# A change to a kernel

A Trainium2 kernel in raw Bass. Each change is traced through the code before it is run; then its result is given, and at the end why.

## The inputs

From the reference program:

~~~python
D_MODEL = 1024
BATCH = 1
SEQ = 1024
DEPTH = 1
DEC_BATCH = 8
DEC_SEQ = 4
PAST_LEN = 8192
PAGE_SIZE = 128
D_MIX = D_MODEL
D_CONV = D_MIX // 2
D_LRU = D_MIX - D_CONV
CONV_GROUPS = 8
LRU_HEADS = 8
LRU_HEAD_DIM = D_LRU // LRU_HEADS
CONV_WIDTH = 31
LRU_CONV_WIDTH = 4
LRU_C = 8.0
D_FF = 2816
D_PLE = 256
D_IN = 2 * D_CONV + 2 * D_LRU
EPS = 1e-6
FFN_RES_WEIGHT = 0.5
kernel_name = "hymba_conformer_rglru_macaron_step"
~~~

The reference program's inputs, by name, type and shape:

~~~text
x_prompt: float32 [1, 1024, 1024]
x_sample: float32 [8, 4, 1024]
cache_conv: float32 [1, 8, 30, 512]
state_lru_conv: float32 [1, 8, 3, 512]
state_lru_h: float32 [1, 8, 512]
p_prompt: float32 [1, 1, 1024, 256]
p_sample: float32 [1, 8, 4, 256]
ffn1_pre_g: float32 [1, 1024]
ffn1_post_g: float32 [1, 1024]
ffn1_w_gu: float32 [1, 1024, 5632]
ffn1_w_down: float32 [1, 2816, 1024]
mix_pre_g: float32 [1, 1024]
mix_post_g: float32 [1, 1024]
w_in: float32 [1, 1024, 2048]
conv_w: float32 [1, 31, 512]
conv_b: float32 [1, 512]
conv_norm_g: float32 [1, 512]
lru_conv_w: float32 [1, 4, 512]
lru_conv_b: float32 [1, 512]
lru_wa: float32 [1, 8, 64, 64]
lru_ba: float32 [1, 512]
lru_wx: float32 [1, 8, 64, 64]
lru_bx: float32 [1, 512]
lru_lambda: float32 [1, 512]
w_out: float32 [1, 1024, 1024]
ffn2_pre_g: float32 [1, 1024]
ffn2_post_g: float32 [1, 1024]
ffn2_w_gu: float32 [1, 1024, 5632]
ffn2_w_down: float32 [1, 2816, 1024]
ple_norm_g: float32 [1, 1024]
ple_w_gate: float32 [1, 1024, 1024]
ple_w_proj: float32 [1, 256, 1024]
ple_post_g: float32 [1, 1024]
~~~

## The kernel

This version passes the check below. Parts that the changes do not touch are left out, as marked.

~~~python
from contextlib import ExitStack
import concourse.bass as bass
from concourse import mybir
F32 = mybir.dt.float32
F32R = mybir.dt.float32r
ALU = mybir.AluOpType
ACT = mybir.ActivationFunctionType
P = 128
D = 1024
KT = D // P
FF = 2816
NJ = 4
# ... lines 13 to 17 left out
C = TOK // NC
# ... lines 19 to 27 left out
G = 2
NI = FF // P // G
# ... lines 30 to 34 left out
STEP = NC * (2 * G + KT)
# ... lines 36 to 44 left out
def out_tiles(c):
    return [2 * (n % 4) + t for n in OUT_UNITS[c] for t in range(2)]
PLE_SEQ = [(c, n) for c in range(NC) for n in OUT_UNITS[c]]
def ring_plan():
    at, n = {}, 0
    def put(*key):
        nonlocal n
        at[key if len(key) > 1 else key[0]] = n
        n += 1
    def put_ple(c, v, ts):
        for t in ts:
            put("ple", c, v % 4, t)
    for c in range(NC):
        for k in range(KT):
            put("xT", c, k)
        if c == 0:
            put("params")
        n += 4
    at["ffn", 0] = n - 4 * NC
    assert n == at["ffn", 0] + 4 * NC
    n = at["ffn", 0] + NI * STEP
    for c in range(NC):
        for t in range(4):
            put("vg", c, t)
    for u in (2, 3, 4, 5):
        for c in range(NC):
            for t in range(2):
                put("in", u, c, t)
    for c in range(NC):
        for t in range(2):
            put("in", 6, c, t)
    put("state")
    for c in range(NC):
        for t in range(2):
            put("in", 7, c, t)
    for c in range(NC):
        for m in out_tiles(c):
            put("wout", c, m)
    at["ffn", 1] = n
    n += NI * STEP
    for u in PLE_SEQ[:2]:
        put_ple(*u, (0, 1))
    for c in range(NC):
        for k in range(PT):
            put("pT", c, k)
# ... lines 90 to 99 stand in the diff
NORMS = ([("pre1", c, KT) for c in range(NC)]
         + [(n, c, KT) for c in range(NC) for n in ("post1", "pre2")]
         + [("conv", c, NJ) for c in range(NC)]
         + [(n, c, KT) for c in range(NC) for n in ("post2", "pre3")]
         + [(n, c, KT) for c in range(NC) for n in ("post3", "pre4")]
         + [("post4", c, KT) for c in range(NC)])
NORM = {(n, c): i for i, (n, c, _) in enumerate(NORMS)}
TILES = [t for _, _, t in NORMS]
BEHIND = [i for i, (n, _, _) in enumerate(NORMS) if not n.startswith("pre")]
# ... lines 109 to 116 stand in the diff
    at, n = {}, 0
    first = NORM["conv", 0]
    def norm(i):
        nonlocal n
        at["norm", i], at["spread", i] = n, n + 1
        n += 2
    for i in CHAIN[:first]:
        norm(i)
    for p, slots in enumerate(PAIR_SLOTS):
# ... lines 126 to 132 left out
    for i in CHAIN[first:]:
        norm(i)
    return at
RING, RING_N = ring_plan()
AUX = aux_plan()
WIDE0 = {"ffn1": 0, "mix": 2 * NI, "ffn2": 2 * NI + 16, "ple": 4 * NI + 16}
N_WIDE = WIDE0["ple"] + 8
def gate_at(f, i, c):
    if isinstance(i, int) and i == 0 and f == 0:
        return RING["ffn", f] + 4 * c - KT * (NC - 1 - c)
    if isinstance(i, int) and i == 0 and c == NC - 1:
        return RING["ffn", f] + (4 + KT) * c
    return RING["ffn", f] + 4 * c
def down_at(f, i, c):
    if isinstance(i, int) and i == 0 and f == 1 and c < NC - 1:
        return RING["ffn", f] + 4 * (NC - 1) + KT * c
    return RING["ffn", f] + 4 * NC + KT * c
EARLY = 5
def gate_tile(f, i, c, t):
    if isinstance(i, int) and (f, i, c) == (1, 0, 2):
        return RING["ffn", f] + 4 * 2 + KT + EARLY + t
    if isinstance(i, int) and i == NI - 1:
        return RING["ffn", f] + ((0, 1, 2, 3), (4, 13, 14, 15), (16, 25, 26, 27))[c][t]
    return gate_at(f, i, c) + t
def down_tile(f, i, c, m):
    if isinstance(i, int) and (f, i, c) == (1, 0, 1) and m >= EARLY:
        return RING["ffn", f] + 4 * 3 + KT + m
    if isinstance(i, int) and i == NI - 1:
        return RING["ffn", f] + (5, 17, 28)[c] + m
# ... lines 162 to 164 left out
def build(nc, a, out):
    ctx = ExitStack()
    with ctx:
# ... lines 168 to 287 left out
        psum_free = sem("psum_free")
# ... lines 289 to 291 left out
        wide_hi = sem("wide_hi")
# ... lines 293 to 391 left out
        def _(sp_eng):
# ... lines 393 to 417 left out
            def store(n):
                c, q = divmod(n, 3)
                w, r0 = min(P, C - P * q), C * c + P * q
                eng.wait_ge(psum_free, RING["yT", c, 2 * q + 1] + 1)
# ... lines 422 to 454 left out
            for g, name in enumerate(("lru_wa", "lru_wx")):
                w = a[name][0].rearrange("(j two) r n -> two r j n", two=2)
                for half in range(2):
                    eng.dma_start(gate_raw[64 * half:64 * half + 64, g, :, 64 * half:64 * half + 64],
                                  w[half]).then_inc(gate_in, 16)
# ... lines 460 to 501 left out
        def _(eng):
# ... lines 503 to 532 left out
            eng.wait_ge(psum_full, RING["ffn", 0] + NI * STEP)
# ... lines 534 to 536 left out
            eng.wait_ge(sq_done, SQ0[NORM["pre2", 2] + 1])
# ... lines 538 to 550 left out
        def _(eng):
            def bank(n, ncols=C):
                if n >= BANKS:
                    eng.wait_ge(psum_free, n - BANKS + 1)
                return ps[:, n % BANKS, 0:ncols]
# ... lines 556 to 564 left out
            def tile_product(dst, s, t, c, mid=None, xs=(x_hi, x_lo)):
                for k in range(KT):
                    wh, wl = wide(s, k, t)
                    mm = passes(dst, wh, wl, xs[0][:, k, cols(c)], xs[1][:, k, cols(c)],
                                k == 0, k == KT - 1)
                    if k == KT - 1:
                        mm.then_inc(psum_full, 1)
                    if mid:
                        mid(k)
# ... lines 574 to 583 left out
            def norm_sum(name, c):
                i = NORM[name, c]
                n = AUX["norm", i]
                eng.wait_ge(add_done, ADD0[i + 1])
                if n >= 2:
                    eng.wait_ge(aux_free, n - 1)
                for q in range(3):
                    t0 = min(P * q, C - P)
                    mm = eng.matmul(ps_aux[:, n % 2, q:q + 1], ssum[:, i % 2, t0:t0 + P],
                                    ones[:, 0:1], start=True, stop=True)
                mm.then_inc(aux_full, 1)
            def norm_spread(name, c):
                i = NORM[name, c]
                n = AUX["spread", i]
                eng.wait_ge(inv_done, POS[i] + 1)
                eng.wait_ge(aux_free, n - 1)
                for q in range(3):
                    w = min(P, C - P * q)
                    mm = eng.matmul(ps_aux[:, n % 2, P * q:P * q + w],
                                    std[:, 4 + q:5 + q].broadcast_to([P, P]), ident[:, P - w:P],
                                    start=True, stop=True)
                mm.then_inc(aux_full, 1)
            def down_products(f, i, c, ms=range(KT), mid=None):
                Q = NI * NC * G * f
                eng.wait_ge(a_lo_done, i * (NC * G) + (Q + 2 * c + 2))
                for m in ms:
                    off = down_tile(f, i, c, m)
                    bank_at(i * STEP, off)
                    dst = ps[:, off % BANKS, 0:C]
                    for t in range(G):
                        sl = slice(t * D + m * P, t * D + m * P + P)
                        mm = passes(dst, wd_hi[:, sl], wd_lo[:, sl], a_hi[:, t, cols(c)],
                                    a_lo[:, t, cols(c)], t == 0, t == G - 1)
                    mm.then_inc(psum_full, 1)
                    if mid:
                        mid(m)
            SPECS = [(0, 0), (0, 1), (1, 0), (1, 1)]
            def gate_products(f, i, c, mid=None, ts=range(4)):
                for t in ts:
                    s, h = SPECS[t]
                    if c == 0 and h == 0:
                        wide_ready(f, i, s)
                    off = gate_tile(f, i, c, t)
                    bank_at(i * STEP, off)
                    tile_product(ps[:, off % BANKS, 0:C], s, h, c, mid and (lambda k: mid(c, t, k)))
            def wide_ready(f, i, s):
                eng.wait_ge(wide_lo, i * 4 + (2 * WIDE0[f"ffn{f + 1}"] + 2 * (s + 1)))
            def down_ready(f, i):
                eng.wait_ge(down_lo, i + (NI * f + 1))
            def ffn_step(f, i):
                for c in range(NC):
                    gate_products(f, i, c)
                down_ready(f, i)
                for c in range(NC):
                    down_products(f, i, c)
            def ffn_first(f, x0, mid):
                for c in range(NC):
                    eng.wait_ge(x_lo_done, x0 + PAIRS * (c + 1))
                    gate_products(f, 0, c, mid=mid)
                    if c == 1:
                        down_ready(f, 0)
                        down_products(f, 0, 0)
                        down_products(f, 0, 1, range(EARLY))
                down_products(f, 0, 1, range(EARLY, KT))
                down_products(f, 0, 2)
            def ffn_last(f, post, pre):
                i = NI - 1
                def in_gates(c, t, k):
                    if (c, t, k) == (1, 1, 4):
# ... lines 653 to 665 stand in the diff
                down_products(f, i, 0)
# ... lines 667 to 675 stand in the diff
                    w = min(P, C - P * q)
                    mm = eng.transpose(dst[:, P * q:P * q + w],
                                       src(3 * c + q)[0:w, k * P:k * P + P], ident[0:w, 0:w])
                mm.then_inc(psum_full, 1)
            eng.wait_ge(const_ready, 4)
            for c in range(NC):
# ... lines 682 to 684 left out
                if c == 0:
                    eng.wait_ge(rows_in, 16 * (len(VECTORS) + 3))
                    dst = bank(RING["params"], 512)
# ... lines 688 to 696 left out
                norm_sum("pre1", c)
# ... lines 698 to 700 left out
                norm_spread("pre1", c)
                start_products(gate_at(0, 0, c) + 3, SPECS[3:], c)
            down_ready(0, 0)
            for c in range(NC):
                down_products(0, 0, c)
            with eng.Fori(1, NI - 1) as i:
                ffn_step(0, i)
            ffn_last(0, "post1", "pre2")
            def vg_group(c, ns, mid=None):
                dsts = [bank(RING["vg", c, n]) for n in ns]
                for k in range(KT):
# ... lines 712 to 719 left out
                    if mid:
                        mid(k)
            def second_norms(k):
                if k == 6:
                    norm_sum("pre2", 1)
                if k == 7:
                    norm_spread("pre2", 1)
# ... lines 727 to 736 stand in the diff
                if n == 2:
                    eng.wait_ge(wide_lo, 2 * (WIDE0["mix"] + 2))
                tile_product(bank(RING["vg", 0, n]), n // 2, n % 2, 0)
            vg_group(1, (0, 1, 2, 3), second_norms)
            vg_group(2, (0, 1))
            vg_group(2, (2, 3), third_norms)
            def lru_gates(x):
                j, c, t = lru_tile(x)
                for g, which in enumerate("ri"):
                    n = AUX[which, x]
                    eng.wait_ge(aux_free, n - 1)
# ... lines 748 to 758 stand in the diff
                j, s = divmod(t, CSLOT)
                n = AUX["conv", t]
                eng.wait_ge(aux_free, n - 1)
                if s == 0:
# ... lines 763 to 765 left out
                for cc in range(CG):
                    dst = ps_aux[:, n % 2, cc * NOUT:cc * NOUT + NOUT]
                    for back in range(2):
                        mm = eng.matmul(dst, toep(t)[:, cc, back, :],
# ... lines 770 to 776 stand in the diff
                if c == 0:
                    eng.wait_ge(wide_lo, 2 * (WIDE0["mix"] + u + 1))
                for t in range(2):
                    tile_product(bank(RING["in", u, c, t]), u % 2, t, c)
# ... lines 781 to 787 left out
            def gelu_hook(n):
                if n % 4 == 3:
                    norm_sum("conv", n // 4)
                if n % 4 == 0 and n:
                    norm_spread("conv", n // 4 - 1)
            in_unit(6, gelu_hook)
# ... lines 794 to 799 left out
            in_unit(7, lambda n: gelu_hook(n + 6))
            def out_unit(c, n):
                v = WIDE0["mix"] + 8 + n
# ... lines 803 to 806 left out
                for t in range(2):
                    at = 2 * OUT_UNITS[c].index(n) + t
                    tile_product(bank(RING["wout", c, 2 * (n % 4) + t]), v % 2, t, c,
                                 lambda k: out_norms(c, at, k), (y_hi, y_lo))
            def out_norms(c, at, k):
                if (c, at, k) == (0, 0, 7):
                    norm_spread("conv", 2)
                if (c, at, k) == (1, 0, 5):
                    norm_sum("post2", 0)
                if (c, at, k) == (1, 1, 4):
                    norm_spread("post2", 0)
                if (c, at, k) == (2, 0, 6):
                    norm_sum("post2", 1)
                if (c, at, k) == (2, 1, 5):
                    norm_spread("post2", 1)
                if (c, at, k) == (2, 3, 2):
                    norm_sum("pre3", 0)
                if (c, at, k) == (2, 4, 2):
                    norm_spread("pre3", 0)
# ... lines 826 to 828 left out
            def first_norms(c, t, k):
                if (c, t, k) == (1, 0, 0):
                    norm_sum("pre3", 1)
                if (c, t, k) == (1, 0, 5):
                    norm_spread("pre3", 1)
# ... lines 834 to 850 left out
            def ple_gates(c, n, mid=None):
# ... lines 852 to 855 left out
                for t in range(2):
                    tile_product(bank(RING["ple", c, n % 4, t]), v % 2, t, c,
                                 mid and (lambda k: mid(t, k)))
            def ple_proj(c, n):
                q = n % 4
                for t in range(2):
                    dst = bank(RING["ple", c, q, 2 + t])
# ... lines 863 to 867 left out
            def ple_unit(s, mid=None):
                ple_gates(*PLE_SEQ[s], mid)
                ple_proj(*PLE_SEQ[s])
            def to_tokens(c):
                for q in range(3):
                    w = min(P, C - P * q)
                    for half in range(2):
                        n = RING["yT", c, 2 * q + half]
                        eng.wait_ge(psum_free, n - BANKS + 1)
                        for k in range(4):
                            kk = 4 * half + k
                            eng.wait_ge(y_fin, PAIRS * c + kk // 2 + 1)
                            mm = eng.transpose(ps[0:w, n % BANKS, k * P:k * P + P],
                                               acc[:, kk, C * c + P * q:C * c + P * q + w],
                                               ident[:, :])
                        mm.then_inc(psum_full, 1)
# ... lines 884 to 890 left out
            ple_unit(2)
            ple_unit(3)
            def fifth(t, k):
                if (t, k) == (0, 3):
                    norm_sum("pre4", 1)
                if (t, k) == (1, 1):
                    norm_spread("pre4", 1)
                if (t, k) == (1, 7):
                    norm_sum("post3", 2)
            def ninth(t, k):
                if (t, k) == (0, 3):
                    norm_sum("pre4", 2)
                if (t, k) == (1, 1):
                    norm_spread("pre4", 2)
                if (t, k) == (1, 6):
                    norm_sum("post4", 0)
            ple_unit(4, fifth)
            ple_unit(5, lambda t, k: (t, k) == (0, 2) and norm_spread("post3", 2))
            ple_unit(6)
# ... lines 910 to 920 stand in the diff
            to_tokens(2)
        @block.scalar
        def _(eng):
# ... lines 924 to 928 left out
            def split_half(v, h, s=None, gain=None, last_use=None):
                if s is None:
                    s, gain = v % 2, wide_gain(v)
                if last_use is None and v >= 2:
                    last_use = wide_last_use(v - 2)
                if last_use is not None and h == 0:
                    eng.wait_ge(psum_full, last_use)
                eng.wait_ge(raw_in[h], v * 16 + 16)
                if gain is None:
                    sl = slice(h * HALF, (h + 1) * HALF)
                    eng.activation(w_hi[s][:, sl], raw[:, sl], ACT.Copy).then_inc(wide_hi, 1)
                    return
                for k in range(4 * h, 4 * h + 4):
                    sl = slice(k * WIDE, (k + 1) * WIDE)
                    ins = eng.activation(w_hi[s][:, sl], raw[:, sl], ACT.Copy, scale=vec(gain, k))
                ins.then_inc(wide_hi, 1)
            def split_wide(v):
                for h in range(2):
                    split_half(v, h)
            def split_down(d, last_use=None):
                if last_use is not None:
                    eng.wait_ge(psum_full, last_use)
                eng.wait_ge(rawd_in, d * 16 + 16)
                eng.activation(wd_hi[:, :], rawd[:, :], ACT.Copy).then_inc(down_hi, 1)
# ... lines 953 to 965 left out
            def root(name, c):
                i = NORM[name, c]
                n = AUX["norm", i]
                eng.wait_ge(aux_full, n + 1)
                if i > 0:
                    eng.wait_ge(inv_done, POS[i])
                eng.activation(std[:, 0:3], ps_aux[:, n % 2, 0:3], ACT.Sqrt,
                               scale=1.0 / (P * TILES[i]), bias=eps_t[:, :]).then_inc(aux_free, 1)
            def spread(name, c):
                i = NORM[name, c]
                n = AUX["spread", i]
                eng.wait_ge(aux_full, n + 1)
                eng.activation(rstd_tile(i), ps_aux[:, n % 2, 0:C], ACT.Copy).then_inc(aux_free, 1)
# ... lines 979 to 996 left out
            def hidden_hi(f, i, c, h):
                R, Q = RING["ffn", f], NI * NC * G * f
                eng.wait_ge(prod_done, NC * G * i + (Q + 2 * c + h + 1))
                if not isinstance(i, int) or i:
                    eng.wait_ge(psum_full, STEP * i + (R - STEP + 4 * NC + KT * (c + 1)))
# ... lines 1002 to 1020 left out
            def halves(f, i):
                def next_half(s, h):
                    V = WIDE0[f"ffn{f + 1}"]
                    if isinstance(i, int) and i == NI - 1:
                        split_half(V + 2 * NI + s, h)
                    else:
                        split_half(i * 2 + (V + 2 + s), h, s, f"ffn{f + 1}_pre_g",
                                   i * STEP + (gate_tile(f, i, 2, 1 + 2 * s) + 1))
                return next_half
            def down_hi_part(f, i):
                split_down(i + NI * f, None if isinstance(i, int) and i == 0
                           else i * STEP + RING["ffn", f])
# ... lines 1033 to 1039 left out
            def post_square(f, post, c, m):
                square(NORM[post, c], m, acc_tile(c, m)[:, 0, :], psum_free,
                       (NI - 1) * STEP + down_tile(f, NI - 1, c, m) + 1)
            def ffn_last(f, post, pre, x0):
                i = NI - 1
                half = halves(f, i)
                def pair(c, q):
                    apply_pair(pre, c, x0, acc_tile, q)
# ... lines 1048 to 1053 left out
                for m in range(KT):
                    post_square(f, post, 0, m)
                root(post, 0)
                if f == 0:
                    eng.wait_ge(taps_out, 16 * 2 * NJ)
                spread(post, 0)
                silu(f, i, 1, 1)
                pair(0, 0)
                hidden_hi(f, i, 1, 0)
                hidden_hi(f, i, 1, 1)
                pair(0, 1)
                silu(f, i, 2, 0)
# ... lines 1066 to 1081 stand in the diff
                for q in range(3):
                    n, r0 = (P, C * c + P * q) if q < 2 else (C - 2 * P, C * c + 2 * P)
                    if c == 2 and q == 2:
                        n = LAST - 2 * P
                        eng.dma_start(x_in8[n:n + NB * DEC, 0, :],
# ... lines 1087 to 1091 left out
            for c in range(NC):
                for k in range(KT):
# ... lines 1094 to 1096 left out
                    square(NORM["pre1", c], k, ps[:, n % BANKS, 0:C])
                if c == 0:
                    eng.wait_ge(half_done, 1)
                    split_wide(0)
                    split_wide(1)
                root("pre1", c)
                spread("pre1", c)
# ... lines 1104 to 1110 left out
            for j in range(NJ):
                for half in range(2):
                    first = rev[:, j, 2 * BLK * half + BLK - 1:2 * BLK * half + BLK]
                    rows_of = bass.AP(tensor=first.tensor, offset=first.offset,
                                      ap=[first.ap[0], [-1, BLK], [1, BLK]])
                    eng.dma_start(toep_dram[P * j:P * j + P, half, :, :], rows_of
# ... lines 1117 to 1119 left out
            ffn_last(0, "post1", "pre2", 0)
# ... lines 1121 to 1129 left out
                eng.wait_ge(psum_free, ring_n + 1)
                eng.activation(glu[:, b, :], glu[:, b, :], ACT.Sigmoid).then_inc(sig_done, 1)
            def glu_batch(c):
                for t in range(2):
# ... lines 1134 to 1140 stand in the diff
            pre2_pair(1, 3)
            for m in range(KT):
                post_square(0, "post1", 2, m)
            root("pre2", 1)
            spread("pre2", 1)
            root("post1", 2)
            spread("post1", 2)
            pre2_pair(2, 0)
# ... lines 1149 to 1158 stand in the diff
            split_wide(WIDE0["mix"] + 3)
            def conv_evict(t):
                j, s = divmod(t, CSLOT)
                n = AUX["conv", t]
# ... lines 1163 to 1170 left out
            split_wide(WIDE0["mix"] + 4)
# ... lines 1172 to 1174 left out
            split_wide(WIDE0["mix"] + 5)
# ... lines 1176 to 1205 left out
            for p, slots in enumerate(PAIR_SLOTS):
# ... lines 1207 to 1210 left out
                if p == NC:
                    split_wide(WIDE0["mix"] + 6)
# ... lines 1213 to 1271 left out
                square(NORM["post2", c], at, oc_tile(c, m)[:, 0, :], psum_free,
                       RING["wout", c, m] + 1)
            def pre3_pair(c, q):
                apply_pair("pre3", c, 3 * PAIRS, oc_tile, q)
# ... lines 1276 to 1303 left out
            for at, m in enumerate(out_tiles(2)):
                oc_copy(2, m)
                if at == 0:
                    root("post2", 1)
                if at == 1:
                    split_wide(OUT0 + 6)
                    spread("post2", 1)
                if at == 2:
                    root("pre3", 0)
                    pre3_pair(1, 0)
                if at == 3:
                    split_wide(OUT0 + 7)
                    spread("pre3", 0)
                if at == 4:
                    pre3_pair(1, 1)
                if at == 5:
                    split_wide(WIDE0["ffn2"])
                    pre3_pair(1, 2)
            split_wide(WIDE0["ffn2"] + 1)
# ... lines 1323 to 1333 left out
            def hook(c, at):
                if (c, at) == (0, "g1"):
                    root("pre3", 1)
                    spread("pre3", 1)
                    down_hi_part(1, 0)
                if (c, at) == (0, "u0"):
                    root("post2", 2)
                if (c, at) == (0, "lo"):
                    spread("post2", 2)
                if (c, at) == (1, "u0"):
                    pre3_pair(2, 0)
                if (c, at) == (1, "lo"):
# ... lines 1346 to 1353 left out
                        first_down(1, m)
                    root("pre3", 2)
                    spread("pre3", 2)
            ffn_step(1, 0, hook)
# ... lines 1358 to 1366 stand in the diff
            def gate_unit(s):
                gates(s)
                next_split(s)
            def next_split(s):
# ... lines 1371 to 1379 stand in the diff
                for q in range(3):
                    w, n = min(P, C - P * q), 3 * c + q
                    if n >= 2:
                        eng.wait_ge(y_out[n % 2], 16 * (n // 2))
                    for half in range(2):
                        k = RING["yT", c, 2 * q + half]
                        eng.wait_ge(psum_full, k + 1)
                        if q + half == 0:
                            eng.wait_ge(psum_free, k)
                        eng.activation(y_stage[0:w, n % 2, 512 * half:512 * half + 512],
# ... lines 1390 to 1402 stand in the diff
            pre4_pair(1, 3)
            gate_unit(3)
            for m in range(KT):
                post_square(1, "post3", 2, m)
            root("pre4", 1)
            spread("pre4", 1)
            gates(4)
            root("post3", 2)
            next_split(4)
            spread("post3", 2)
            for q in range(4):
                pre4_pair(2, q)
                if q < 3:
                    gate_unit(5 + q)
# ... lines 1417 to 1433 stand in the diff
            stage_out(2)
        @block.vector
        def _(eng):
# ... lines 1437 to 1444 left out
            def bank(n):
                eng.wait_ge(psum_full, n + 1)
                return ps[:, n % BANKS, 0:C]
# ... lines 1448 to 1467 left out
            def split_half(v, h):
                for k in range(4 * h, 4 * h + 4):
                    split_tile(v, k)
            def split_wide(v):
                for h in range(2):
                    split_half(v, h)
            def split_down(d):
                eng.wait_ge(down_hi, d + 1)
                eng.tensor_tensor(wd_lo[:, :], rawd[:, :], f32(wd_hi[:, :]), ALU.subtract
                                  ).then_inc(down_lo, 1)
            def add_square(i, m):
                eng.wait_ge(sq_done, SQ0[i] + m + 1)
                if ADD0[i] + m - 1 > 0:
                    eng.wait_ge(add_done, ADD0[i] + m - 1)
                eng.tensor_tensor(ssum[:, i % 2, :], ssum[:, i % 2, :], sq[:, (ADD0[i] + m - 1) % SQ, :],
                                  ALU.add
                                  ).then_inc(add_done, 1)
            def add_squares(name, c):
                i = NORM[name, c]
                for m in range(1, TILES[i]):
                    add_square(i, m)
            def invert(name, c):
                i = NORM[name, c]
                eng.wait_ge(aux_free, AUX["norm", i] + 1)
                if i:
                    eng.wait_ge(aux_full, AUX["spread", CHAIN[POS[i] - 1]] + 1)
                eng.reciprocal(std[:, 4:7], std[:, 0:3]).then_inc(inv_done, 1)
            def rstd(name, c):
                i = NORM[name, c]
                eng.wait_ge(aux_free, AUX["spread", i] + 1)
                return rstd_tile(i)
            def apply_pair(post, c, x0, src, gain, pre, q, mid=None):
# ... lines 1500 to 1511 left out
                eng.tensor_tensor(two, two, f32(x_lo[:, m:m + 2, cols(c)]), ALU.add
                                  ).then_inc(x_new if pre else y_fin, 1)
# ... lines 1514 to 1578 left out
            def down(f, i, c, m):
                off = down_tile(f, i, c, m)
                src = bank_at(i * STEP, off)
                if isinstance(i, int) and i == 0:
                    eng.tensor_copy(acc[:, m, cols(c)], src).then_inc(psum_free, 1)
                    return
                before = down_at(f, None, c) + m - STEP
                eng.wait_ge(psum_free, STEP * i + (before + 1))
                eng.tensor_tensor(acc[:, m, cols(c)], src, acc[:, m, cols(c)], ALU.add
                                  ).then_inc(psum_free, 1)
            def ffn_step(f, i, hook=None):
                for c in range(NC):
                    hidden_chunk(f, i, c, tiles(f, i), hook and (lambda at: hook(c, at)))
                    if c == 0:
                        split_down(i + NI * f)
                down_sums(f, i)
            def down_sums(f, i):
                for c in range(NC):
                    for m in range(KT):
                        down(f, i, c, m)
# ... lines 1599 to 1607 left out
            def ffn_last(f, post, pre, x0):
                i = NI - 1
                def pair(c, q, mid=None):
                    apply_pair(post, c, x0, acc_tile, half_gain(f), pre, q, mid)
# ... lines 1612 to 1623 left out
                split_down(i + NI * f)
# ... lines 1625 to 1629 left out
                for m in range(KT):
                    down(f, i, 0, m)
                    if m > 1:
                        add_square(NORM[post, 0], m - 1)
                add_square(NORM[post, 0], KT - 1)
                take(1, 1)
                invert(post, 0)
                pair(0, 0)
                take(1, 2)
                pair(0, 1, last_up)
                low(1)
                take(2, 0)
                for m in range(KT):
                    down(f, i, 1, m)
                    if m == 2:
                        pair(0, 2)
# ... lines 1646 to 1664 stand in the diff
                        n = RING["pT", c, k]
                        eng.wait_ge(pt_hi, PT * c + k + 1)
                        eng.tensor_tensor(a_lo[:, k, cols(c)], ps[:, n % BANKS, 0:C],
                                          f32(a_hi[:, k, cols(c)]), ALU.subtract
                                          ).then_inc(psum_free, 1)
            def vectors():
# ... lines 1671 to 1680 left out
                for f in range(2):
                    g0 = ROW[f"ffn{f + 1}_post_g"]
# ... lines 1683 to 1707 left out
            for c in range(NC):
                i = NORM["pre1", c]
                for k in range(KT):
# ... lines 1711 to 1716 left out
                    if k:
                        add_square(i, k)
                if c == 0:
                    vectors()
                    split_wide(0)
                    split_wide(1)
                invert("pre1", c)
                hidden_chunk(0, 0, c, tiles(0, 0),
                             lambda at: (c, at) == (2, "g0") and split_down(0))
# ... lines 1726 to 1730 left out
            ffn_last(0, "post1", "pre2", 0)
# ... lines 1732 to 1746 left out
            def value(n, c, j):
                put_g(c, j, bank(n), rstd("pre2", c))
            def glu_gate(n, c, j):
                b = glu_n[0] % 2
                src = bank(n)
                if glu_n[0] >= 2:
                    eng.wait_ge(glu_done, glu_n[0] - 1)
                eng.tensor_tensor(glu[:, b, :], src, rstd("pre2", c), ALU.mult
# ... lines 1755 to 1775 left out
                    glu_mult(2 * c + j, c, j)
            def post1_pair(c, q):
                apply_pair("post1", c, 0, acc_tile, half_gain(0), "pre2", q)
            eng.wait_ge(psum_full, RING["vg", 0, 0] + 1)
# ... lines 1780 to 1786 stand in the diff
            post1_pair(1, 3)
            glu_mults(0)
            for m in range(1, KT):
                add_square(NORM["post1", 2], m)
                if m == 4:
                    invert("pre2", 1)
            values(1)
# ... lines 1794 to 1804 stand in the diff
            eng.wait_ge(psum_full, RING["ffn", 0] + NI * STEP)
            eng.memset(gate_raw[:, :, :, :], 0.0).then_inc(gate_zero, 1)
            def to_blocks(j):
                eng.wait_ge(glu_done, 6 * (j // 2 + 1))
# ... lines 1809 to 1831 left out
            split_wide(WIDE0["mix"] + 3)
# ... lines 1833 to 1837 left out
            split_wide(WIDE0["mix"] + 4)
# ... lines 1839 to 1843 left out
            split_wide(WIDE0["mix"] + 5)
            def lru_front(x):
# ... lines 1846 to 1856 left out
                src = bank(RING["in", 4 + x // 6, c, t])
                r = rstd("pre2", c)
# ... lines 1859 to 1959 left out
                eng.tensor_tensor(ge[:, n % 2, :], src, rstd("pre2", c), ALU.mult
                                  ).then_inc(psum_free, 1)
# ... lines 1962 to 2012 left out
            split_wide(WIDE0["mix"] + 9)
# ... lines 2014 to 2016 left out
            def out_pair(c, q):
                apply_pair("post2", c, 3 * PAIRS, oc_tile, mix_gain, "pre3", q)
            OUT0 = WIDE0["mix"] + 8
            split_wide(OUT0 + 2)
            split_wide(OUT0 + 3)
            add_squares("post2", 0)
            invert("post2", 0)
            out_pair(0, 0)
            split_wide(OUT0 + 4)
            out_pair(0, 1)
            split_wide(OUT0 + 5)
            out_pair(0, 2)
            out_pair(0, 3)
            add_squares("post2", 1)
            invert("post2", 1)
            split_wide(OUT0 + 6)
            out_pair(1, 0)
            invert("pre3", 0)
            split_wide(OUT0 + 7)
            out_pair(1, 1)
            split_wide(WIDE0["ffn2"])
            out_pair(1, 2)
            split_wide(WIDE0["ffn2"] + 1)
            def hook(c, at):
                if (c, at) == (0, "g0"):
                    out_pair(1, 3)
                if (c, at) == (0, "g1"):
                    for m in range(1, KT):
                        add_square(NORM["post2", 2], m)
                        if m == 4:
                            invert("pre3", 1)
                if (c, at) == (0, "u1"):
                    invert("post2", 2)
                if (c, at) == (0, "lo"):
                    split_down(NI)
# ... lines 2052 to 2055 left out
            eng.wait_ge(psum_free, RING["ffn", 1])
            for c in range(NC):
                if c == 2:
                    out_pair(2, 2)
                    out_pair(2, 3)
                    invert("pre3", 2)
                    eng.wait_ge(psum_free, gate_tile(1, 0, 2, 0))
                hidden_chunk(1, 0, c, tiles(1, 0), lambda at: hook(c, at))
            for m in range(EARLY, KT):
                down(1, 0, 1, m)
            for m in range(KT):
                down(1, 0, 2, m)
                tiles(1, 0)(1, m)
# ... lines 2069 to 2077 stand in the diff
            def gated(s):
                c, n = PLE_SEQ[s]
                for t in range(2):
                    src = bank(RING["ple", c, n % 4, 2 + t])
                    eng.wait_ge(gate_sig, 2 * s + t + 1)
                    z = acc[:, 2 * (n % 4) + t, cols(c)]
                    eng.tensor_tensor(z, src, z, ALU.mult).then_inc(psum_free, 1)
            def next_split(s):
                c, n = PLE_SEQ[s]
                if c == 2 and n < 6 or c < 2 and n not in OUT_UNITS[c + 1]:
                    split_wide(WIDE0["ple"] + n + 2)
            def ple_unit(s):
                gates(s)
                gated(s)
                next_split(s)
            def finish(c, q):
# ... lines 2094 to 2106 stand in the diff
            post3_pair(1, 2)
            ple_unit(2)
            post3_pair(1, 3)
            ple_unit(3)
            for m in range(1, KT):
# ... lines 2112 to 2142 stand in the diff
def lru_tile(x):
    u, r = divmod(x, 6)
    c, t = divmod(r, 2)
    return 2 * u + t, c, t
# ... lines 2147 to 2156 left out
def kernel(**inputs):
# ... lines 2158 to 2167 left out
    for i, (name, shape) in enumerate(_OUTS):
# ... lines 2169 to 2172 left out
~~~

## The check

Each version is built for the chip and then run in the instruction-level simulator with its race detector on. The run must end, and the outputs must be finite and agree with the reference within bounds. A version can fail by a data race, a semaphore race, a deadlock, NaN or inf, wrong values, a read of memory that it has not written, or a refusal by the build. The simulator fills memory that was never written with NaN and refuses most reads of bytes that still belong to an earlier tile. The race detector takes semaphore waits and drains, with what follows from them, as order. Queue order serves between TensorE's matmuls and transposes, except in the row-tile case below; on another engine it does not order a compute instruction's write after an earlier compute instruction's read, whatever the distance. It also counts as data races, when nothing orders them, two engines on one PSUM bank and 32-partition quadrant, reads included; two matmuls from different row tiles of one tiling mode into one bank and quadrant; and two Pool instructions in which different Q7 cores both read or both write the same 16 partitions, the cores being counted from each operand's start partition. A wait on an engine's compute instruction covers its earlier compute instructions. Most reads of SBUF or PSUM bytes last written under another tensor's name are refused, padding included.

## Change 1, to the kernel above

~~~diff
--- before.py
+++ after.py
@@ -90,10 +90,13 @@
     for u in PLE_SEQ[:2]:
         put_ple(*u, (2, 3))
     for c, v in PLE_SEQ[2:]:
-        put_ple(c, v, range(4))
-        if c == 2 and v >= 6:
-            for s in range(6):
-                put("yT", v - 6, s)
+        for t in range(4):
+            put_ple(c, v, (t,))
+            if (c, v, t) == (2, 7, 0):
+                for s in range(6):
+                    put("yT", 0, s)
+    for s in range(6):
+        put("yT", 1, s)
     for s in range(6):
         put("yT", 2, s)
     return at, n
@@ -109,8 +112,7 @@
 SQ0 = [sum(TILES[:i]) for i in range(len(TILES) + 1)]
 ADD0 = [sum(t - 1 for t in TILES[:i]) for i in range(len(TILES) + 1)]
 CHAIN = list(range(len(NORMS)))
-for _a, _b in (("pre2", "post1"), ("pre3", "post2"), ("pre4", "post3")):
-    CHAIN[NORM[_a, 0]], CHAIN[NORM[_b, 1]] = NORM[_b, 1], NORM[_a, 0]
+CHAIN[NORM["pre3", 0]], CHAIN[NORM["post2", 1]] = NORM["post2", 1], NORM["pre3", 0]
 POS = {i: n for n, i in enumerate(CHAIN)}
 PAIR_SLOTS = ((0, 1), (2, 3, 4), (5, 6, 7), (8, 9, 10), (11, 12, 13), (14, 15))
 def aux_plan():
@@ -653,13 +655,11 @@
                         norm_sum(post, 0)
                     if (c, t, k) == (1, 2, 1):
                         norm_spread(post, 0)
+                    if (c, t, k) == (2, 3, 4):
+                        norm_sum(pre, 0)
                 def in_downs(m):
-                    if m == 1:
+                    if m == 2:
                         norm_spread(post, 1)
-                    if m == 3:
-                        norm_sum(pre, 0)
-                    if m == 7:
-                        norm_spread(pre, 0)
                 gate_products(f, i, 0)
                 gate_products(f, i, 1, ts=(0,))
                 down_ready(f, i)
@@ -667,9 +667,11 @@
                 gate_products(f, i, 1, in_gates, (1, 2, 3))
                 gate_products(f, i, 2, ts=(0,))
                 down_products(f, i, 1)
-                gate_products(f, i, 2, ts=(1, 2, 3))
+                gate_products(f, i, 2, in_gates, (1, 2, 3))
+                norm_spread(pre, 0)
+                down_products(f, i, 2, (0,))
                 norm_sum(post, 1)
-                down_products(f, i, 2, mid=in_downs)
+                down_products(f, i, 2, range(1, KT), in_downs)
             def to_features(src, n, c, k):
                 dst = bank(n)
                 for q in range(3):
@@ -727,10 +729,8 @@
                     norm_sum("post1", 2)
                     norm_spread("post1", 2)
             def third_norms(k):
-                if k == 2:
+                if k == 4:
                     norm_sum("pre2", 2)
-                if k == 6:
-                    norm_spread("pre2", 2)
             eng.wait_ge(wide_lo, 2 * (WIDE0["mix"] + 1))
             eng.wait_ge(x_lo_done, PAIRS)
             for n in range(4):
@@ -748,11 +748,12 @@
                     passes(ps_aux[:, n % 2, 0:C], gw_hi[:, g, j, :], gw_lo[:, g, j, :],
                            xc_hi[:, x % 2, :], xc_lo[:, x % 2, :], True, True
                            ).then_inc(aux_full, 1)
-            def in_unit(u, behind=None):
+            def in_unit(u, behind=None, mid=None):
                 eng.wait_ge(wide_lo, 2 * (WIDE0["mix"] + u + 1))
                 for c in range(NC):
                     for t in range(2):
-                        tile_product(bank(RING["in", u, c, t]), u % 2, t, c)
+                        tile_product(bank(RING["in", u, c, t]), u % 2, t, c,
+                                     mid and (lambda k: mid(c, t, k)))
                         if behind:
                             behind(2 * c + t)
             def conv_slot(t):
@@ -770,7 +771,7 @@
                                         gt(j)[:, 1 - back:1 - back + NOUT, CG * s + cc],
                                         start=back == 0, stop=back == 1)
                 mm.then_inc(aux_full, 1)
-            in_unit(2)
+            in_unit(2, mid=lambda c, t, k: (c, t, k) == (0, 0, 1) and norm_spread("pre2", 2))
             in_unit(3)
             for p, slots in enumerate(PAIR_SLOTS):
                 u, c = 4 + p // NC, p % NC
@@ -910,11 +911,9 @@
             ple_unit(7)
             ple_unit(8, ninth)
             ple_unit(9, lambda t, k: (t, k) == (0, 3) and norm_spread("post4", 0))
-            norm_sum("post4", 1)
-            ple_unit(10)
-            to_tokens(0)
-            norm_spread("post4", 1)
-            ple_unit(11)
+            tenth = {(0, 2): norm_sum, (1, 2): norm_spread}
+            ple_unit(10, lambda t, k: (t, k) in tenth and tenth[t, k]("post4", 1))
+            ple_unit(11, lambda t, k: (t, k) == (0, 7) and to_tokens(0))
             norm_sum("post4", 2)
             norm_spread("post4", 2)
             to_tokens(1)
@@ -1066,16 +1065,22 @@
                 pair(0, 2)
                 half(0, 0)
                 pair(0, 3)
+                for m in range(3):
+                    post_square(f, post, 1, m)
                 silu(f, i, 2, 1)
-                for m in range(KT):
-                    post_square(f, post, 1, m)
-                root(post, 1)
+                root(pre, 0)
+                post_square(f, post, 1, 3)
                 hidden_hi(f, i, 2, 0)
                 hidden_hi(f, i, 2, 1)
+                for m in range(4, KT):
+                    post_square(f, post, 1, m)
+                spread(pre, 0)
+                half(0, 1)
+                root(post, 1)
                 spread(post, 1)
-                root(pre, 0)
-                half(0, 1)
-                spread(pre, 0)
+                half(1, 0)
+                pair(1, 0)
+                half(1, 1)
                 half(1, 0)
                 half(1, 1)
             for c in range(NC):
@@ -1134,7 +1139,6 @@
                     sigmoid_glu(2 * c + t, RING["vg", c, 2 + t])
             def pre2_pair(c, q):
                 apply_pair("pre2", c, 0, acc_tile, q)
-            pre2_pair(1, 0)
             pre2_pair(1, 1)
             glu_batch(0)
             pre2_pair(1, 2)
@@ -1149,10 +1153,9 @@
             glu_batch(1)
             for q in range(1, 4):
                 pre2_pair(2, q)
+            split_wide(WIDE0["mix"] + 2)
             root("pre2", 2)
-            split_half(WIDE0["mix"] + 2, 0)
             spread("pre2", 2)
-            split_half(WIDE0["mix"] + 2, 1)
             glu_batch(2)
             eng.wait_ge(gate_in, 64)
             eng.activation(gw_hi[:, :, :, :], gate_raw[:, :, :, :], ACT.Copy).then_inc(gw_hi_done, 1)
@@ -1358,9 +1361,9 @@
             with eng.Fori(1, NI - 1) as i:
                 ffn_step(1, i)
             ffn_last(1, "post3", "pre4", 6 * PAIRS)
-            def gates(s):
+            def gates(s, ts=(0, 1)):
                 c, n = PLE_SEQ[s]
-                for t in range(2):
+                for t in ts:
                     eng.wait_ge(psum_free, RING["ple", c, n % 4, t] + 1)
                     z = acc[:, 2 * (n % 4) + t, cols(c)]
                     eng.activation(z, z, ACT.Sigmoid).then_inc(gate_sig, 1)
@@ -1371,9 +1374,10 @@
                 c, n = PLE_SEQ[s]
                 if c == 2 and n < 6 or c < 2 and n not in OUT_UNITS[c + 1]:
                     split_wide(WIDE0["ple"] + n + 2)
-            def z_squares(c):
+            def z_squares(c, ms=range(KT)):
                 i = NORM["post4", c]
-                for b, m in enumerate(out_tiles(c)):
+                for b in ms:
+                    m = out_tiles(c)[b]
                     square(i, b, acc[:, m, cols(c)], psum_free,
                            RING["ple", c, m // 2, 2 + m % 2] + 1)
             def stage_out(c):
@@ -1390,13 +1394,12 @@
                                        ps[0:w, k % BANKS, :], ACT.Copy).then_inc(psum_free, 1)
             def pre4_pair(c, q):
                 apply_pair("pre4", c, 6 * PAIRS, acc_tile, q)
+            split_down(2 * NI, RING["ffn", 1] + NI * STEP)
             gates(0)
-            pre4_pair(1, 0)
+            pre4_pair(1, 1)
             next_split(0)
-            split_down(2 * NI, RING["ffn", 1] + NI * STEP)
             gates(1)
             p_to_features()
-            pre4_pair(1, 1)
             next_split(1)
             pre4_pair(1, 2)
             gate_unit(2)
@@ -1417,17 +1420,20 @@
             z_squares(0)
             root("pre4", 2)
             spread("pre4", 2)
-            gate_unit(8)
+            gates(8)
             root("post4", 0)
+            next_split(8)
             spread("post4", 0)
             z_squares(1)
             gate_unit(9)
             root("post4", 1)
+            spread("post4", 1)
             gate_unit(10)
+            z_squares(2, range(6))
+            gates(11, (0,))
             stage_out(0)
-            spread("post4", 1)
-            gate_unit(11)
-            z_squares(2)
+            gates(11, (1,))
+            z_squares(2, (6, 7))
             root("post4", 2)
             spread("post4", 2)
             stage_out(1)
@@ -1646,19 +1652,30 @@
                     if m == 5:
                         pair(0, 3)
                 take(2, 1)
-                add_squares(post, 1)
+                add_square(NORM[post, 1], 1)
+                add_square(NORM[post, 1], 2)
                 take(2, 2)
                 take(2, 3)
+                invert(pre, 0)
                 close(2)
+                add_square(NORM[post, 1], 3)
+                add_square(NORM[post, 1], 4)
                 low(2)
-                invert(post, 1)
+                for m in (5, 6, 7):
+                    add_square(NORM[post, 1], m)
                 for k in range(KT):
                     tiles(f, i)(0, k)
-                invert(pre, 0)
-                for m in range(KT):
+                    if k == 3:
+                        invert(post, 1)
+                for m in range(3):
+                    down(f, i, 2, m)
+                pair(1, 0)
+                for m in range(3, 6):
                     down(f, i, 2, m)
                 for k in range(KT):
                     tiles(f, i)(1, k)
+                for m in (6, 7):
+                    down(f, i, 2, m)
             def p_to_features():
                 for c in range(NC):
                     for k in range(PT):
@@ -1780,7 +1797,6 @@
             eng.memset(gsrc[0][:, SEQ:], 0.0)
             eng.memset(gsrc[1][:, SEQ:], 0.0)
             values(0)
-            post1_pair(1, 0)
             post1_pair(1, 1)
             glu_gates(0)
             post1_pair(1, 2)
@@ -1794,11 +1810,12 @@
             glu_gates(1)
             invert("post1", 2)
             post1_pair(2, 0)
+            post1_pair(2, 1)
             glu_mults(1)
-            for q in range(1, 4):
-                post1_pair(2, q)
+            post1_pair(2, 2)
+            post1_pair(2, 3)
+            split_wide(WIDE0["mix"] + 2)
             invert("pre2", 2)
-            split_wide(WIDE0["mix"] + 2)
             values(2)
             glu_gates(2)
             glu_mults(2)
@@ -2069,9 +2086,9 @@
             with eng.Fori(1, NI - 1) as i:
                 ffn_step(1, i)
             ffn_last(1, "post3", "pre4", 6 * PAIRS)
-            def gates(s):
+            def gates(s, ts=(0, 1)):
                 c, n = PLE_SEQ[s]
-                for t in range(2):
+                for t in ts:
                     src = bank(RING["ple", c, n % 4, t])
                     eng.tensor_tensor(acc[:, 2 * (n % 4) + t, cols(c)], src, rstd("pre4", c), ALU.mult
                                       ).then_inc(psum_free, 1)
@@ -2094,13 +2111,12 @@
                 apply_pair("post4", c, None, acc_tile, lambda m: vec("ple_post_g", m), None, q)
             def post3_pair(c, q):
                 apply_pair("post3", c, 6 * PAIRS, acc_tile, half_gain(1), "pre4", q)
+            split_down(2 * NI)
             gates(0)
-            post3_pair(1, 0)
+            post3_pair(1, 1)
             next_split(0)
-            split_down(2 * NI)
             gates(1)
             p_to_features()
-            post3_pair(1, 1)
             gated(0)
             gated(1)
             next_split(1)
@@ -2112,31 +2128,42 @@
                 add_square(NORM["post3", 2], m)
                 if m == 4:
                     invert("pre4", 1)
-            ple_unit(4)
+            gates(4)
+            gated(4)
             invert("post3", 2)
+            next_split(4)
             for q in range(4):
                 post3_pair(2, q)
                 if q < 3:
                     ple_unit(5 + q)
             add_squares("post4", 0)
             invert("pre4", 2)
-            ple_unit(8)
+            gates(8)
+            gated(8)
             invert("post4", 0)
+            next_split(8)
+            add_squares("post4", 1)
             finish(0, 0)
             finish(0, 1)
-            add_squares("post4", 1)
-            ple_unit(9)
+            gates(9)
+            gated(9)
             invert("post4", 1)
+            next_split(9)
             finish(0, 2)
             finish(0, 3)
             ple_unit(10)
-            eng.wait_ge(psum_free, RING["ple", 2, 3, 0])
             finish(1, 0)
+            gates(11, (0,))
+            for m in range(1, 6):
+                add_square(NORM["post4", 2], m)
             finish(1, 1)
-            ple_unit(11)
-            add_squares("post4", 2)
+            eng.wait_ge(psum_free, RING["ple", 2, 3, 1])
+            gates(11, (1,))
+            gated(11)
+            add_square(NORM["post4", 2], 6)
+            add_square(NORM["post4", 2], 7)
+            finish(1, 2)
             invert("post4", 2)
-            finish(1, 2)
             finish(1, 3)
             for q in range(4):
                 finish(2, q)
~~~

### Trace

1. Hunks in order.
- `ring_plan`: `yT 0` moves between tiles 0 and 1 of ple (2,7), `yT 1` goes before `yT 2`. PSUM ring numbers.
- `CHAIN`: only the pre3/post2 swap stays. `POS`, aux slots, `inv_done`.
- TensorE `ffn_last`: `norm_sum(pre, 0)` at gate (2,3,4), `norm_spread(pre, 0)` before the downs of chunk 2, `norm_sum(post, 1)` after down 0, spread after down 2.
- `third_norms` and `in_unit`: pre2/2 sum at k=4, its spread inside unit 2.
- TensorE tail: post4/1 norms are hooks in unit 10, `to_tokens(0)` is a hook in unit 11.
- ScalarE `ffn_last`: squares, roots, spreads and `half` calls reordered. `pair(1, 0)` added. `w_hi`, `wide_hi`, `sq`.
- ScalarE mix: `pre2_pair(1, 0)` removed, split mix+2 moved.
- ScalarE ple: `gates` and `z_squares` take subsets, `split_down` first, `stage_out(0)` inside unit 11.
- VectorE `ffn_last`: adds, inverts, downs, `pair(1, 0)`.
- VectorE mix and ple: matching reorders, with an explicit `psum_free` wait for ple (2,3,1).

2. Ring: is the tail consumed in ring order? Let tile (2,7,0) be number r. `yT 0` takes r+1 to r+6, and tiles 1, 2, 3 take r+7 to r+9. TensorE issues product tile 0. In `tile_product` the line `mm.then_inc(psum_full, 1)` precedes `mid(k)`, so at (0,7) the full count for r goes out before the transposes. ScalarE does `gates(11, (0,))`, `stage_out(0)`, `gates(11, (1,))`. VectorE frees r, then waits `psum_free >= RING["ple", 2, 3, 1]`, i.e. all below r+7, before freeing r+7. The counts agree.

3. Aux chain: do the PE and the plan agree for f=0? With natural order the plan gives sum/spread post1/0, pre2/0, post1/1. PE issues sum post/0, spread post/0, sum pre/0 at (2,3,4), spread pre/0, sum post/1, spread post/1. VectorE inverts post/0, pre/0, post/1. ScalarE roots run post/0, pre/0, post/1. Same order on all, so the `POS[i]` waits on `inv_done` match.

4. Can the new `ffn_last` order deadlock? `norm_spread(pre, 0)` on PE needs `invert(pre, 0)`, which VectorE issues after `take(2, 3)`. That take needs the third gate tile of chunk 2, ring offset 27, whose bank was last offset 19, down (1,2), already summed. `root(pre, 0)` on ScalarE needs the PE sum at (2,3,4), which waits the adds of pre/0, done in pairs (0,1) to (0,3). `invert(post, 1)` comes after `tiles(0, 3)`, needing only `half(0, 0)`. ScalarE does `half(0, 1)` then `root(post, 1)`. VectorE's `tiles(0, 4)` needs `half(0, 1)`, which precedes. `pair(1, 0)` on VectorE needs `spread(post, 1)`, sent by PE after down m=2, offset 30, reusing the bank of offset 22, down (1,5), already freed. No cycle shows.

5. Square count: `post_square(f, post, 1, m)` now runs m=0..2, 3, 4..7: eight squares. Adds on VectorE are 1, 2, then 3, 4, then 5, 6, 7: seven. `ADD0` and `SQ0` agree. Squares of pre/1 in `pair(1, 0)` come after these on both engines. The size of `SQ` is in left-out lines.

6. ScalarE halves: how many calls are made? The hunk adds `half(1, 0)`, `pair(1, 0)`, `half(1, 1)` after `spread(post, 1)`. The two following context lines, `half(1, 0)` and `half(1, 1)`, are not removed. The whole list is half(0,0), half(0,1), half(1,0), half(1,1), half(1,0), half(1,1): six where the old body had four. In the final step `next_half` runs `split_half(V + 2 * NI + s, h)`. NI is 2816/128/2 = 11, so for f=0 v = 0+22+1 = 23 = mix+1.

7. What does the second `half(1, 0)` wait for? `split_half(23, 0)` waits `psum_full` for `wide_last_use(21)` and `raw_in[0] >= 23*16+16 = 384`. Both were met by the first call and stay met, being `wait_ge`. It then rewrites `w_hi[1]` half 0 from `raw` half 0 and increments `wide_hi` again. Nothing printed in this path waits for VectorE to have finished v=23.

8. Who reads `w_hi[1]` meanwhile? VectorE's `tiles(f, i)(1, k)` forms the low part from `raw` and `w_hi` for the same v. These reads come after VectorE's `pair(1, 0)` and downs m=3..5. ScalarE's own `pair(1, 0)` may make it wait for that VectorE pair, but not for the later tile reads. If the tile wait is the count 2v+1 = 47 on `wide_hi`, as `wide_hi` increments once per half, the first `half(1, 0)` meets it. The repeated activation writes the same bytes after that increment, and no wait separates it from VectorE's reads in k=0..3. The same holds for half 1. The wait of `tiles` itself stands in left-out lines, but it precedes one increment per half in the passing code.

9. Does the rewrite have another conflict? After the low parts are done, the raw buffer may be refilled for v=24 by the DMA in left-out lines, and PE may read `w_hi[1]` for mix+1 once `wide_lo` reaches 2*(mix+2). Neither is held behind the extra activations. Engines run unsynchronized except through semaphores, as the Trainium skill's architecture overview says, so these orders cannot be assumed.

10. The count afterwards: `wide_hi` stays two too high after f=0, and four after f=1. A VectorE split for v=24, `WIDE0["mix"] + 2`, waiting for 49 is met already by the duplicates, so it may read `w_hi[0]` while ScalarE's `split_wide(WIDE0["mix"] + 2)` is still to come. All increments come from ScalarE in order, so this is an early wait rather than competing increments. Too large a count cannot block a `wait_ge`.

11. Remaining places. Mix: `pre2_pair(1, 0)` and `post1_pair(1, 0)` move into `ffn_last` on both engines, pairs 1, 2, 3 stay, so x counts hold. Ple: both engines do `pair(1, 0)` in `ffn_last`, then (1,1). `split_down(2 * NI)` moves first on both. These balance. `norm_spread("pre2", 2)` at (0,0,1) in unit 2 follows its sum at k=4 of the last vg group.

12. Weighing: the ring, aux and pair moves balance, and no cycle was found. The doubled halves rewrite `w_hi` beside VectorE's reads with no ordering wait, and push `wide_hi` ahead so that later splits are unguarded. Wrong values could follow, but the race detector would meet the unordered accesses first. The forecast is a data race in the first `ffn_last`.

Verdict before the run: it fails with a data race (chance of passing: 3 in 100).

### Result

The version failed with a data race.

~~~text
RaceCondition: Single-core race (core 0)
WRITE(w_hi1_52) without proper synchronization with prior op READ(w_hi1_52) which is DVE instruction #852, but this WRITE is only synchronized with DVE instructions through #848.
Prior Instruction I-10286 : DVE TensorScalarPtr wait:S[wide_hi]>=47 out=[dt.float32r@w_lo1_54_set:[[2048, 128], [1, 256]]] in=[dt.float32@raw_55_set:[[2048, 128], [1, 256]], dt.float32@params_63_set+16:[[384, 128], [1, 1]], dt.float32@w_hi1_52_set:[[2048, 128], [1, 256]]] op0=AluOpType.mult reverse0=False op1=AluOpType.subtract reverse1=False apply_transpose=False is_tensor_scalar_addr=False is_scalar_tensor_tensor=True is_tensor_tensor_scan=False negate_second_output=False 
Current Instruction I-7797 : ACT Activation wait:S[raw_in0]>=384 out=[dt.float32r@w_hi1_52_set:[[2048, 128], [1, 256]]] in=[dt.float32@raw_55_set:[[2048, 128], [1, 256]], 0, dt.float32@params_63_set+16:[[384, 128], [1, 1]], 0] func=ActivationFunctionType.Copy 
~~~

## Trying a fix

Steps 6 to 8 found this: `ACT Activation` rewrites `w_hi1_52`, its `raw_in0` count of 384 already met, while DVE #852 reads it after `wide_hi` reached 47. ACT is ordered behind DVE only through #848. The repair must leave one call per half.

~~~diff
--- before.py
+++ after.py
@@ -1081,6 +1081,4 @@
                 half(1, 0)
                 pair(1, 0)
-                half(1, 1)
-                half(1, 0)
                 half(1, 1)
             for c in range(NC):
~~~

Each half of v = 23 is then written once, before the `wide_hi` increment that releases its readers, and the total again fits `split_wide(WIDE0["mix"] + 2)`. The same body serves f = 1. Keeping `half(1, 0)` before `pair(1, 0)` brings no cycle: its raw refill needs only VectorE's tiles of v = 22, issued before its own pair. The risk left is a second fault in the reordered squares, aux slots or tail, whose helpers are partly left out; their printed orders agree. Chance of passing: 85 in 100.

The patched version passed the check.

The run confirms that the patched version ends, race-free and with right values; it was not run on a chip. The patch cures the fault: it takes out the two repeated calls and adds no wait. It gives up none of the reordering, and no other printed place makes a half twice. The try's account of what the refill of `raw` needs rests on left-out lines. The other hunks passed together; no run tested one of them alone.

## Why change 1 failed

The deciding rule comes from the check: a write after another engine's read must be ordered behind that read by semaphore waits or drains, directly or through what follows from them. Before the change each half was written once, ahead of its increment, so no reader of that half's new contents had yet been released when the write came.

The surplus on `wide_hi` had a second effect: after the first `ffn_last` it stood at 50 where 48 was due, so waits for 49 and 50 on behalf of v=24 would come already met.

The architecture page says engines synchronize only through semaphores, so the race is real on a chip. A rewrite from unchanged `raw` stores the same bytes, but the early waits would likely give wrong low parts (not run).

The trace in hindsight. The forecast was right, by the real cause; steps 6 and 8 decided it. The message settles the count that step 8 left conditional. Step 4 is false in "whose bank was last offset 19" and "reusing the bank of offset 22": those subtract eight. `ps_aux` takes two of the eight PSUM banks, so `ps` has at most six, giving 21 and 24 with six. It also says "third gate tile" for t=3, the fourth. Step 9's refill of `raw` and step 5's `SQ` rested on left-out lines. Step 10's second fault, the surplus count, follows from the code; the failing run stopped at the race and did not show it, and the patched version does not have it.

To carry over. When calls that fill a shared buffer and raise a counter are moved, list every call in the resulting function, context lines included, and compare the total with what the consumer's waits expect. A repeated fill must be ordered behind the readers that the first fill already released; the waits written for the first fill need not cover them.
